# A change to a kernel

A Trainium2 kernel in raw Bass. Each change is traced through the code before it is run; then its result is given, and at the end why.

## The inputs

From the reference program:

~~~python
D_MODEL = 1024
BATCH = 1
SEQ = 256
DEPTH = 1
CHUNK = 64
Q_BLOCK = 128
MEM_LEN = 256
MEM_HEADS = 4
MEM_DIM = D_MODEL // MEM_HEADS
FOX_DIM = 64
FOX_W = D_MODEL // 4
FOX_HEADS = FOX_W // FOX_DIM
DIFF_QK_DIM = 32
DIFF_V_DIM = 2 * DIFF_QK_DIM
DIFF_W = D_MODEL // 4
DIFF_HEADS = DIFF_W // DIFF_V_DIM
HGRN_DIM = 128
HGRN_W = D_MODEL - FOX_W - DIFF_W
HGRN_HEADS = HGRN_W // HGRN_DIM
MIX_W = FOX_W + DIFF_W + HGRN_W
IN_SIZES = (FOX_W, FOX_W, FOX_W, FOX_HEADS, DIFF_W, DIFF_W, DIFF_W, HGRN_W, HGRN_W, HGRN_W, HGRN_W)
IN_W = sum(IN_SIZES)
N_EXPERTS = 16
N_GROUPS = 4
EXPERTS_PER_GROUP = N_EXPERTS // N_GROUPS
TOP_K = 2
EXPERT_FF = D_MODEL // 2
ALPHA = (2 * DEPTH) ** 0.25
BETA = (8 * DEPTH) ** -0.25
LN_EPS = 1e-5
DEPTH_2 = 2
HEAD_DIM = 64
N_SLOTS = D_MODEL // HEAD_DIM
A_HEADS = 8
A_LATENT = 128
IDX_HEADS = 8
IDX_DIM = 64
A_TOPK_MAX = 256
B_HEADS = 8
B_KV_HEADS = 2
B_WINDOW = 128
C_HEADS = 16
C_KV_HEADS = 2
CMP_BLOCK = 32
CMP_STRIDE = 16
SLC_BLOCK = 64
def setup_inputs(seed=0):
    out = dict(first_inputs(seed))
    for name, value in second_inputs(seed + 1).items():
        if name != "x":
            out[name + "_2"] = value
    return out
def setup_inputs(seed=0):
    import zlib
    import numpy as np
    out = dict(_drawn_inputs(seed))
    spreads = {}
    factors = {'lam_k2': 8.0,
     'diff_norm_g': 2.829,
     'hgrn_norm_g': 3.123,
     'ev_ckv_gain_2': 8.0,
     'ev_sinks_2': 64.0,
     'od_pe_k_2': 27.071,
     'od_pe_v_2': 4.287}
    for name, (base, spread) in spreads.items():
        noise = np.random.default_rng([zlib.crc32(name.encode()), seed]).standard_normal(out[name].shape)
        drawn = base * np.exp(spread * noise) if base else spread * noise
        out[name] = jnp.asarray(drawn.astype(out[name].dtype))
    for name, factor in factors.items():
        out[name] = (out[name] * factor).astype(out[name].dtype)
    return out
~~~

## The kernel

This version passes the check below. Parts that the changes do not touch are left out, as marked.

~~~python
import math
from contextlib import ExitStack
import numpy as np
import concourse.bass as bass
from concourse import mybir
ALU = mybir.AluOpType
ACT = mybir.ActivationFunctionType
AX = mybir.AxisListType
F32 = mybir.dt.float32
R32 = mybir.dt.float32r
P = 128
T = 256
TT = T // P
D = 1024
KT = D // P
# ... lines 16 to 22 left out
EPS = 1e-5
# ... lines 24 to 29 left out
E1, FF1 = 16, 512
E2, FF2 = 8, 3584
# ... lines 32 to 38 left out
def shape_constants():
    p = np.arange(P)
    q = np.arange(T)
    eye = np.eye(P)
# ... lines 43 to 129 left out
def two_block_kernel(nc, I, out):
    ctx = ExitStack()
    with ctx:
# ... lines 133 to 143 left out
        hT, hT_r = sb_rounded("hT", [P, KT, T])
        yT, yT_r = sb_rounded("yT", [P, KT, T])
        memT, memT_r = sb_rounded("memT", [P, KT, T])
        mkT, mkT_r = sb_rounded("mkT", [P, KT, T])
# ... lines 148 to 151 left out
        S, S_r = sb_rounded("S", [P, 3, TT, T])
# ... lines 153 to 158 left out
        eye, halves = const("eye"), const("halves")
# ... lines 160 to 167 left out
        def tiny(*shape):
            n = int(np.prod(shape))
            o = small_used[0]
            small_used[0] += n
            assert small_used[0] <= 1500, small_used
            v = small[:, o:o + n]
            names = " ".join("abcd"[:len(shape)])
            return v if len(shape) == 1 else v.rearrange(f"p ({names}) -> p {names}",
                                                         **{c: s for c, s in zip("abcd", shape)})
# ... lines 177 to 210 left out
        halves_mem, halves_hT, halves_yT = (hT_r, Region(0, arena_r).get(KT, T)), (yT_r, memT_r), (hT_r, memT_r)
# ... lines 212 to 214 left out
        xgT, xg_rows1 = Region(1536).get(KT, SLOTS), Region(11776).get(D)
# ... lines 216 to 218 left out
        xgT_hi, xgT_lo = rr.get(KT, SLOTS), rr.get(KT, SLOTS)
# ... lines 220 to 230 left out
        n_back = E2 - 1
# ... lines 232 to 235 left out
        mqT = Region().get(KT, T)
# ... lines 237 to 240 left out
        hid_all = S[:].rearrange("p a b c -> p (a b) c")
# ... lines 242 to 266 left out
        wff = tiny(KT, FOX_H)
        foxb = tiny(FOX_H)
        lamv = tiny(4, 32)
        dng, hng = tiny(1), tiny(1)
        rw1, rb1, rw2 = tiny(KT, E1), tiny(E1), tiny(KT, E2)
        ckvg = tiny(P)
        sinks = tiny(8)
        turned_at = small_used[0]
# ... lines 275 to 281 stand in the diff
        nmx, ssum, rsum, esink = tiny(NS, TT), tiny(NS, TT), tiny(NS, TT), tiny(NS, TT)
        nsinks = tiny(8)
        wi = tiny(TT, 8)
        css, cstd, crstd = tiny(TT), tiny(TT), tiny(TT)
        m8 = tiny(TT, 8)
        eps = tiny(1)
        csum, cmx = tiny(32), tiny(32)
        wuk, wuv, w2kv = sb("wuk", [P, 4, P]), sb("wuv", [P, 8, 64]), sb("w2kv", [P, 2, 64])
        tab = sb("tab", [BUCKETS + 1, 16])
        ohot = sb("ohot", [BUCKETS + 1, 3, ROW_W])
        rowbuf = PT[0:16].rearrange("p a b c -> p a (b c)")
# ... lines 293 to 299 stand in the diff
        route_slot, route_gate = tiny(TT, E1 + 1), tiny(TT, E1 + 1)
        route_count = tiny(TT, E1)
        gate_cols, gate_slot = tiny(3, TT, 2), tiny(1)
        crowded = ctx.enter_context(nc.sbuf_tensor("crowded", [P, 2], mybir.dt.int32))
        g3 = sb("g3", [P, TT, 48])
        F = [ctx.enter_context(nc.psum_tensor(f"psF{i}", [P, 512], F32)) for i in range(4)]
        B = [ctx.enter_context(nc.psum_tensor(f"psB{i}", [P, 512], F32)) for i in range(4)]
        def pair(bank, w=T):
            return bank[:, 0:2 * w].rearrange("p (a b) -> p a b", a=2)
# ... lines 309 to 321 left out
        proj_ready, proj_saved = sem("proj_ready"), sem("proj_saved")
# ... lines 323 to 330 left out
        to_act, from_act = sem("dve_to_act"), sem("act_to_dve")
# ... lines 332 to 341 left out
        layers = {"moe1": Layer("moe1", ("w1", "w3", "w2"), 2, E1, FF1, False),
                  "moe2": Layer("moe2", ("moe_w_gate_2", "moe_w_up_2", "moe_w_down_2"), 1, E2, FF2, True)}
# ... lines 344 to 363 left out
        def chunk(src, kt=KT, w=COLS, split=False):
# ... lines 365 to 385 left out
        def unit(stage, kind, args, dest, func=ACT.Copy, scale=1.0):
            units.append((stage, kind, args, dest, func, scale))
            if kind in ("T", "tok", "dup") and args[1] is not None:
                freed[args[1]] = (proj_ready, len(units))
            if kind == "hidden":
                freed[args[1][0]] = (part_used, args[0] + 1)
                freed[args[1][1]] = (proj_ready, len(units))
# ... lines 393 to 405 left out
        def transposes(stage, src, dst, norm=None):
# ... lines 407 to 413 left out
            for j in range(0, KT, 2):
                unit(stage, "tr", (src, j, norm), dst[:, j:j + 2, :])
        def project(stage, kind, x, src, dest, c0, n, func=ACT.Copy, scale=1.0, plain=0):
            for j in range(n):
                c = chunk(kxn(src)[:, :, c0 + j * COLS:c0 + (j + 1) * COLS], split=j >= plain)
                d = dest[:, 2 * j:2 * j + 2, :] if kind == "T" else dest[:, :, j * COLS:(j + 1) * COLS]
                unit(stage, kind, (x, c, KT, COLS, 0, COLS), d, func, scale)
        def residual(stage, src, kt=KT):
# ... lines 422 to 460 left out
        for a in range(2):
            unit("bias rows", "row", (a,), rowbuf[:, a, :])
        unit("parameters turned", "ptr", (), turned_params)
        transposes("ln0 transposed", h, hT, 0)
        w = I["w_in"][0]
        project("mix1", "T", hT, w, hfT, 2052, 2)
        unit("mix1", "tok", (hT, None, KT, FOX_H, 0, FOX_H), ffx)
        project("mix1", "T", hT, w, fqT, 0, 1, scale=0.125)
        project("mix1", "T", hT, w, fkT, 256, 1)
        project("mix1", "tok", hT, w, fv, 512, 1)
        project("mix1b", "T", hT, w, dqT, 772, 1, scale=32.0 ** -0.5)
        project("mix1b", "T", hT, w, dkT, 1028, 1)
        project("mix1b", "tok", hT, w, dv, 1284, 1)
        project("mix1b", "tok", hT, w, hi, 2564, 2)
        project("mix1b", "T", hT, w, hqT, 1540, 2, func=ACT.Silu)
        project("mix1b", "T", hT, w, hgT, 3076, 2, func=ACT.Silu)
# ... lines 477 to 479 left out
            unit("mean squares", "sumsq", (ones[:, 0:P], sqT[:, 2 * a:2 * a + 2, :], 1.0 / P),
                 Wlv[:, 0, 2 * a:2 * a + 2, :])
        residual("out1", I["w_out"][0])
        transposes("ln1 transposed", h, hT, 1)
        project("mem1 queries", "T", hT, I["mem_wq"][0], mqT, 0, 4, scale=1.0 / 16)
# ... lines 485 to 492 stand in the diff
        transposes("mem2 transposed", mem_tok, memT)
        for i in range(2):
            project("mem2 keys and values", "T", memT, I["xa_w_k_2"][i], xa_kv[i][0], 0, 2, plain=1 - i)
            project("mem2 keys and values", "tok", memT, I["xa_w_v_2"][i], xa_kv[i][1], 0, 2)
        for i in range(2):
            transposes(f"ln{3 * i + 3} transposed", h, hT, 3 * i + 3)
            if i == 0:
                w = I["ev_w_in_2"][0]
                c = chunk(kxn(w)[:, :, 512:640], w=128)
                unit("mix2", "tok", (hT, c, KT, 128, 0, 128), ckv)
                c = chunk(kxn(w)[:, :, 1152:1224], w=72)
                unit("mix2", "dup", (hT, c, KT, 72, 0, 1), kiT)
                unit("mix2", "tok", (hT, c, KT, 72, 64, 8), wi, ACT.Copy, 8.0 ** -0.5)
                project("mix2", "T", hT, w, qiT, 640, 2)
                for j in range(8):
                    unit("indexer", "idx", (j,), idx_act[:, j % 2], ACT.Relu, 0.125)
                project("mix2b", "T", hT, w, qaT, 0, 2)
                project("mix2b", "T", hT, w, qbT, 1224, 2, scale=0.125)
                c = chunk(kxn(w)[:, :, 1736:1992])
                unit("mix2b", "dup", (hT, c, KT, 256, 0, 2), kbT)
                unit("mix2b", "tok", (hT, c, KT, 256, 128, 128), vb)
# ... lines 514 to 519 left out
            else:
                w = I["od_w_in_2"][0]
                project("mix3", "T", hT, w, kvcT[:, :, 0:T], 1024, 1)
                def queries(name, j, n):
                    project(name, "T", hT, w, qcT[:, 2 * j:2 * j + 2 * n, :], COLS * j, n, scale=0.125)
# ... lines 525 to 533 left out
                unit("mix3 gates", "tok", (hT, c, KT, 48, 0, 48), g3, ACT.Sigmoid)
# ... lines 535 to 542 left out
                for c0, kd, vd in ((1280, ksT, vs), (1536, kwT, vw)):
                    c = chunk(kxn(w)[:, :, c0:c0 + 256])
                    unit("mix3 keys", "dup", (hT, c, KT, 256, 0, 2), kd)
                    unit("mix3 keys", "tok", (hT, c, KT, 256, 128, 128), vd)
# ... lines 547 to 550 left out
                residual("out3", I["od_w_out_2"][0])
            transposes(f"ln{3 * i + 4} transposed", h, hT, 3 * i + 4)
            project(f"xa{i} queries", "T", hT, I["xa_w_q_2"][i], mqT, 0, 2, scale=128.0 ** -0.5)
            residual(f"xa{i} out", I["xa_w_o_2"][i], 4)
            transposes(f"ln{3 * i + 5} transposed", h, hT, 3 * i + 5)
            if i == 0:
# ... lines 557 to 564 stand in the diff
        more_pt = {stage: Region(0 if stage == "mix2" else at + 3 * TT * T).get(2, TT, T) for stage, at in more_at.items()}
        maps, groups, map_span, bundles = [], [], {}, {}
        def attention(stage, items):
            m0, g0 = len(maps), len(groups)
            for members, dest in items:
# ... lines 570 to 575 left out
                groups.append((len(maps) - 1, dest))
# ... lines 577 to 584 left out
        def s_of(m):
            mp = maps[m]
            if mp["stage"] not in more_s:
                return S[:, mp["at"] % 3], mp["at"] % 3
            n = mp["at"] % NS
            return (S[:, n] if n < 3 else more_s[mp["stage"]][:, n - 3]), n
# ... lines 591 to 676 left out
        def experts_loop(fori, layer, unit, ahead=None):
# ... lines 678 to 707 left out
        def _(sp):
            sp.dma_start(mem_tok, I["mem"][0].rearrange("(t p) d -> p t d", p=P)).then_inc(mem_in, 16)
            sp.dma_start(eye, I["const_wide"][:, EYE]).then_inc(eye_in, 16)
# ... lines 711 to 784 left out
                def unit(u, begin, end):
                    for s in range(layer.per):
                        n = u * layer.per + s
                        where = "in"
                        if begin:
                            where = {0: "first", 1: "second"}.get(s, "in")
                        elif layer.per == 1 and u == 1:
                            where = "second"
                        for i in range(4 * layer.pieces):
                            load(u, s, n, i, where)
                        if not (begin and s == 0):
                            down(u if s else u - 1, (s - 1) % layer.per, n, where)
# ... lines 797 to 833 left out
        def _(pool):
# ... lines 835 to 875 left out
            pool.wait_ge(proj_saved, saved("mem1 values") - 1)
            load_gb(0)
            pool.wait_ge(proj_saved, saved("bias rows"))
# ... lines 879 to 901 left out
            pool.wait_ge(proj_saved, saved("mem2 keys and values") - 1)
# ... lines 903 to 932 left out
            for u in range(1, E2):
# ... lines 934 to 941 left out
            pool.wait_ge(moe2.q["slots_ready"], 2 * E2)
# ... lines 943 to 963 left out
        def _(pe):
            mm = nc.tensor.matmul
# ... lines 966 to 969 left out
            def parts(first, par, part):
                slot = 3 * par + part
                return (x.rearrange("p (a n) -> p a n", a=KT if part < 2 else 2) for x in (w_hi[slot], ring_r[:, slot]))
            def product(bank, x_hi_, x_lo_, w_hi_, w_lo_, start, stop, open_groups=False):
                x1, x2, w1, w2 = (v.bitcast(R32) for v in (x_hi_, x_lo_, w_hi_, w_lo_))
                mm(bank, x1, w1, start=start, stop=False, skip_group_check=open_groups)
                mm(bank, x1, w2, start=False, stop=False, skip_group_check=open_groups)
                return mm(bank, x2, w1, start=False, stop=stop, skip_group_check=open_groups)
# ... lines 978 to 989 left out
            def turned_pair(u, k):
                if u in behind_norm and k % 2 == 0:
                    pe.wait_ge(proj_saved, behind_norm[u] + 1 + k // 2)
            def emit(u):
                stage, kind, args, dest, _, _ = units[u]
# ... lines 995 to 999 left out
                if before is not None and before > 0:
                    pe.wait_ge(proj_saved, before)
# ... lines 1002 to 1011 left out
                elif kind == "T" and args[1] in split_no:
                    whi, wlo = split_weights(args[1])
                    for j in range(2):
                        cols = slice(P * j, P * j + P)
                        for k in range(KT):
                            pair_ready(of, k)
                            last = product(bank[:, T * j:T * j + T], whi[:, k, cols], wlo[:, k, cols], x_hi_[:, k, :],
                                           x_lo_[:, k, :], k == 0, k == KT - 1)
                elif kind == "tok" and args[1] in split_no:
                    whi, wlo = split_weights(args[1])
                    for t in range(TT):
                        rows = slice(P * t, P * t + P)
                        for k in range(KT):
                            pair_ready(of, k)
                            last = product(bank[:, COLS * t:COLS * t + COLS], x_hi_[:, k, rows], x_lo_[:, k, rows],
                                           whi[:, k, :], wlo[:, k, :], k == 0, k == KT - 1)
                elif kind == "T":
                    x, c, kt, w, _, _ = args
                    wt = weights(c)
                    for j in range(2):
                        for k in range(kt):
                            last = mm(bank[:, T * j:T * j + T], wt[:, k, P * j:P * j + P], x[:, k, :],
                                      start=(k == 0), stop=(k == kt - 1))
                elif kind == "tok":
                    x, c, kt, w, c0, n = args
                    wt = weights(c) if c is not None else wff
                    for t in range(TT):
                        for k in range(kt):
                            if t == 0:
                                turned_pair(u, k)
                            last = mm(bank[:, n * t:n * t + n], x[:, k, P * t:P * t + P], wt[:, k, c0:c0 + n],
                                      start=(k == 0), stop=(k == kt - 1))
                elif kind == "dup":
                    x, c, kt, w, c0, groups_ = args
                    wt = weights(c)
                    for g in range(groups_):
                        for k in range(kt):
                            for b in range(2):
                                last = mm(bank[64 * b:64 * b + 64, T * g:T * g + T], wt[:, k, 64 * g:64 * g + 64],
                                          x[:, k, :], start=(k == 0), stop=(k == kt - 1))
                elif kind == "tr":
                    src, j0, _ = args
                    for j in range(2):
# ... lines 1055 to 1069 stand in the diff
                        last = nc.tensor.transpose(bank[:, 64 + 72 * k:136 + 72 * k], norm_rows[0:72, k], eye[0:72, 0:72])
                elif kind == "ctr":
                    for t in range(TT):
                        last = nc.tensor.transpose(bank[:, P * t:P * t + P], ckv[:, t, :], eye)
                elif kind == "pctr":
                    for a in range(2):
                        for t in range(TT):
                            blk = Pc[:, args[0], t, 4 * a:4 * a + 4, :].rearrange("p a b -> p (a b)")
                            last = nc.tensor.transpose(bank[:, T * a + P * t:T * a + P * t + P], blk, eye)
                elif kind == "row":
                    last = mm(bank[0:16, :], tab[:], ohot[:, args[0], :], start=True, stop=True)
                elif kind == "cum":
                    for t in range(TT):
                        for st in range(TT):
                            src, n = args
                            last = mm(bank[:, n * t:n * t + n], tri[:, st, P * t:P * t + P], src[:, st, :],
                                      start=(st == 0), stop=(st == TT - 1))
                elif kind == "sumsq":
                    lhs, sq, _ = args
                    last = mm(bank[:, :], lhs, sq.rearrange("p a b -> p (a b)"), start=True, stop=True)
                elif kind == "uk":
                    for a in range(2):
                        j = args[0] + 2 * a
                        last = mm(bank[:, T * a:T * a + T], wuk[half(j), j // 2, :], qaT[half(j), j // 2, :],
                                  start=True, stop=True)
                elif kind == "idx":
                    j = args[0]
                    for t in range(TT):
                        last = mm(bank[:, T * t:T * t + T], qiT[half(j), j // 2, P * t:P * t + P], kiT[half(j), :],
                                  start=True, stop=True)
                elif kind == "uv":
                    for a in range(2):
                        last = mm(bank[64 * a:64 * a + 64, 0:T], wuv[:, 2 * args[0] + a, :],
                                  olatT[:, 2 * args[0] + a, :], start=True, stop=True)
                elif kind == "cb":
                    for t in range(TT):
                        for n in range(N_CMP):
                            o = 255 + P * t - 16 * n - 31
                            last = mm(bank[:, 16 * (N_CMP * t + n):16 * (N_CMP * t + n) + 16], ohot[:, 2, o:o + P],
                                      tab[:], start=True, stop=True)
                elif kind == "hidden":
                    br, cs = args
                    out = bank[:, 0:256].rearrange("p (h c) -> p h c", h=2)
                    for j in range(16):
                        wt = weights(cs[j // 8]).rearrange("p (h j) c -> p h j c", h=2) if j % 8 == 0 else wt
                        for g in range(2):
                            last = mm(out[64 * g:64 * g + 18], kvcT[half(g), br, j:T + 32:16], wt[half(g), :, j % 8, :],
# ... lines 1117 to 1119 left out
                elif kind == "join":
                    rows = slice(64 * args[0], 64 * args[0] + 18)
                    for br in range(2):
                        for k in range(2):
                            last = mm(bank[:, 32 * br:32 * br + N_CMP], cmp_parts[rows, br, P * k:P * k + P],
                                      joined[rows, k, :], start=(k == 0), stop=(k == 1))
                elif kind == "kc":
                    for g in range(2):
                        for b in range(2):
                            last = mm(bank[64 * b:64 * b + 64, 32 * g:32 * g + 32], w2kv[:, 0, :], geluT[:, 0, g, :],
                                      start=True, stop=True)
                elif kind == "vc":
                    for g in range(2):
                        for b in range(4):
                            last = mm(bank[32 * b:32 * b + 32, 64 * g:64 * g + 64], geluT[:, 1, g, :], w2kv[:, 1, :],
# ... lines 1135 to 1139 left out
            def stay_warm(bank, n):
                for _ in range(n):
                    mm(bank[:, 0:T], eye, const("tri")[:, 0:T], start=True, stop=True)
            def turn_normed(norm, behind=None):
# ... lines 1144 to 1150 left out
                for t in range(TT):
# ... lines 1152 to 1154 left out
                    for u in range(u0, u0 + 4):
                        if t == 0 and u < u0 + 2:
                            pe.wait_ge(proj_saved, u - 1)
# ... lines 1158 to 1160 left out
                        for j in range(2):
                            last = nc.tensor.transpose(proj_bank(u)[:, T * j + P * t:T * j + P * t + P],
                                                       src[:, t, P * (j0 + j):P * (j0 + j) + P], eye)
# ... lines 1164 to 1450 left out
                def unit(u, begin, end):
                    for s in range(per):
                        step(u, s, begin, end)
# ... lines 1454 to 1520 left out
            pe.wait_ge(proj_saved, saved("mem1 transposed"))
# ... lines 1522 to 1525 left out
            run("bias rows")
# ... lines 1527 to 1534 left out
            pe.wait_ge(proj_saved, saved("forget sums"))
# ... lines 1536 to 1543 left out
            pe.wait_ge(proj_saved, saved("mem1 queries"))
# ... lines 1545 to 1548 left out
            run("router1")
            run("compressed bias")
# ... lines 1551 to 1555 left out
            pe.wait_ge(proj_saved, saved("mem2 transposed"))
            run("mem2 keys and values")
            for i in range(2):
                turn_normed(3 * i + 3)
                if i == 0:
                    run("mix2")
                    pe.wait_ge(proj_saved, saved("mix2"))
                    run("indexer")
                    run("mix2b")
                    pe.wait_ge(proj_saved, saved("mix2b"))
# ... lines 1566 to 1568 left out
                    pe.wait_ge(proj_saved, saved("latent keys"))
                    attend("mix2")
                    run("latent out")
                    pe.wait_ge(proj_saved, saved("latent out"))
                    add("out2")
                else:
                    run("mix3")
                    pe.wait_ge(proj_saved, saved("mix3"))
# ... lines 1577 to 1582 left out
                    pe.wait_ge(proj_saved, saved("compressed value parts"))
                    run("compress joined")
                    run("mix3 third queries")
                    pe.wait_ge(proj_saved, saved("compress joined"))
# ... lines 1587 to 1589 left out
                    pe.wait_ge(proj_saved, saved("mix3 last queries"))
                    for t in range(TT):
                        a = add_span("compressed logits")[0] + t
                        pe.wait_ge(res_added, a - 3)
                        for jj in range(8):
                            last = mm(F[a % 4][:, 32 * jj:32 * jj + 32], qcT[:, jj, P * t:P * t + P], kcT[:, jj // 4, :],
# ... lines 1596 to 1601 left out
                    pe.wait_ge(proj_saved, saved("compressed probs"))
# ... lines 1603 to 1606 left out
                pe.wait_ge(proj_saved, saved(f"xa{i} queries"))
# ... lines 1608 to 1610 left out
                if i == 1:
                    run("router2")
# ... lines 1613 to 1618 left out
        def _(act):
            step = Tally(act, act_step)
            asked = [0]
            ap_ = nc.scalar.activation
            def request():
                asked[0] += 1
                act.wait_ge(to_act, asked[0])
            def answer(ins):
# ... lines 1627 to 1636 stand in the diff
                    _, kt, w = chunks[c]
                    act.wait_ge(w_in[slot_of[c]], ready_at[c])
                    if hi_before[c] is not None:
                        act.wait_ge(*freed[hi_before[c]])
                    ap_(ring_r[:, hi_slot[c], 0:kt * w].bitcast(R32), ring[:, slot_of[c], 0:kt * w], ACT.Copy)\
# ... lines 1642 to 1660 left out
            def save_unit(u):
                    _, kind, args, dest, func, scale = units[u]
                    bank = proj_bank(u)
                    act.wait_ge(proj_ready, u + 1)
                    if kind == "tr" and args[2] is not None:
                        for j in range(2):
                            col = slice(args[1] + j, args[1] + j + 1)
                            ins = ap_(dest[:, j, :], bank[:, T * j:T * j + T], ACT.Identity,
                                      bias=bias_T[:, args[2], col], scale=gain_T[:, args[2], col])
                    elif kind in ("T", "tr", "pctr", "uk"):
                        ins = ap_(dest, pair(bank), func, scale=scale)
                    elif kind == "tok":
                        ins = ap_(dest, pair(bank, args[5]), func, scale=scale)
                    elif kind == "dup":
                        ins = ap_(dest, pair(bank) if args[5] == 2 else bank[:, 0:T], func, scale=scale)
                    elif kind == "ptr":
                        ins = ap_(dest, bank[:, 0:208], func)
                    elif kind in ("ctr", "uv"):
                        ins = ap_(dest, bank[:, 0:T], func)
                    elif kind == "idx":
                        if args[0] >= 2:
                            act.wait_ge(idx_used, args[0] - 1)
# ... lines 1683 to 1692 stand in the diff
                        step.did(ap_(dest, pair(bank), ACT.Ln, bias=eps, scale=args[2]))
                        step.wait()
                        ins = ap_(dest, dest, ACT.Exp, scale=-0.5)
                    elif kind == "cb":
                        for par in range(2):
# ... lines 1698 to 1700 left out
                    elif kind == "hidden":
                        for base in (0, 64):
                            ins = ap_(dest[base:base + 18], bank[base:base + 18, 0:256], func)
                    elif kind == "join":
                        ins = ap_(dest, bank[:, 0:64].rearrange("p (a c) -> p a c", a=2)[:, :, 0:N_CMP], func)
                    elif kind == "kc":
                        for b in range(2):
                            rows = slice(64 * b, 64 * b + 64)
                            ins = ap_(dest[rows, :, 16 * b:16 * b + 16],
                                      bank[rows, 0:64].rearrange("p (a b) -> p a b", a=2)[:, :, 0:16], func)
                    elif kind == "vc":
                        ins = ap_(dest, bank[:, 0:128].rearrange("p (a b) -> p a b", a=2), func)
                    ins.then_inc(proj_saved, 1)
            def exps(m):
                mp, (buf, n) = maps[m], s_of(m)
                act.wait_ge(max_ready, m + 1)
                if "mask" not in mp:
                    src, sign = pair(F[mp["at"] % 4]), 1.0
# ... lines 1719 to 1722 left out
                if "sink" in mp:
                    j = mp["sink"]
                    ap_(esink[:, n], nmx[:, n], ACT.Exp, bias=sinks[:, j:j + 1])
                for t in range(TT):
                    w = keys_of(m, t)
                    ins = ap_(buf[:, t, 0:w], src[:, t, 0:w], ACT.Exp, bias=nmx[:, n, t:t + 1], scale=sign,
# ... lines 1729 to 1736 left out
            def save_group(g):
                last, dest = groups[g]
                act.wait_ge(pv_done, last + 1)
                bank = B[g % 2]
                src = pair(bank) if len(dest.shape) == 3 else bank[:, 0:T]
                ap_(dest, src, ACT.Copy).then_inc(o_saved, 1)
# ... lines 1743 to 1820 left out
                def unit(u, begin, end):
                    for s in range(per):
                        step(u, s, begin and s == 0, end and s == per - 1, end)
                    if direct and not begin:
                        act.wait_ge(y_out, u * 16)
# ... lines 1826 to 1876 left out
            act.wait_ge(proj_saved, saved("parameters turned"))
# ... lines 1878 to 1880 left out
            for u in range(*span("mix1")):
                save_one(u)
                if u == forget:
                    request()
                    answer(ap_(lame, lams, ACT.Exp))
# ... lines 1886 to 1891 left out
                elif u == forget + 1:
                    answer(ap_(ffe, ffe, ACT.Ln, bias=1.0))
                    step.did(ap_(bcT, hkT, ACT.Ln, bias=1.0))
                    step.wait()
                elif u == forget + 2:
                    answer(ap_(hkT, hfT, ACT.Sigmoid, scale=-1.0))
# ... lines 1898 to 1910 left out
            for a in range(2):
                act.wait_ge(hg_pv, 2 + a)
                answer(ap_(oT[:, 2 * a:2 * a + 2, :], pair(B[a]), ACT.Copy))
            squares = range(*span("mean squares"))
            for u in squares:
                act.wait_ge(proj_ready, u + 1)
                step.did(ap_(units[u][3], pair(proj_bank(u)), ACT.Ln, bias=eps, scale=units[u][2][2]))
            step.wait()
            for u in squares:
                ap_(units[u][3], units[u][3], ACT.Exp, scale=-0.5).then_inc(proj_saved, 1)
# ... lines 1921 to 1931 left out
            save("router1")
# ... lines 1933 to 1935 left out
            save("compressed bias")
# ... lines 1937 to 1942 left out
            for i in range(2):
# ... lines 1944 to 1948 left out
                if i == 0:
# ... lines 1950 to 1952 left out
                    for u in range(first, end):
# ... lines 1954 to 1957 left out
                        if u == first + 2:
                            request()
                            answer(ap_(cstd, css, ACT.Sqrt))
# ... lines 1961 to 1966 left out
                else:
# ... lines 1968 to 1982 left out
                    answer(ap_(pc, pc, ACT.Exp))
# ... lines 1984 to 2000 left out
                if i == 1:
                    save("router2")
# ... lines 2003 to 2005 left out
                    e = route[:, 16:32]
                    answer(ap_(e, e, ACT.Exp))
                    save("count2")
                    routed_layer(layers["moe2"], lambda: first_sum(layers["moe2"], ALPHA2))
                else:
# ... lines 2011 to 2017 stand in the diff
            step = Tally(dve, dve_step)
            answered = [0]
            def ask(ins):
                ins.then_inc(to_act, 1)
                answered[0] += 1
            def answer():
                dve.wait_ge(from_act, answered[0])
            def do(ins):
                step.did(ins)
                step.wait()
            norms = [0]
            def sums(src, j):
                for t in range(TT):
                    ins = V.bn_stats(stats[:, t, j, :], src[:, t, COLS * j:COLS * j + COLS])
# ... lines 2032 to 2056 left out
            def inputs_turned(stage, transposed, x, halves_):
                for i in range(len(input_pairs[stage][1])):
                    dve.wait_ge(proj_saved, span(transposed)[0] + i + 1)
                    input_pair(stage, i, x, halves_)
            def inputs_attended(stage, i, group):
                dve.wait_ge(o_saved, group + 1)
                input_pair(stage, i, yT, halves_yT)
            def last_norm():
                for t in range(TT):
# ... lines 2066 to 2073 stand in the diff
                    answer()
                    do(V.reciprocal(rstd[:, t:t + 1], std[:, t:t + 1]))
                    V.scalar_tensor_tensor(out=h[:, t], in0=h[:, t], scalar=rstd[:, t:t + 1], in1=gb[:, 1],
                                           op0=ALU.mult, op1=ALU.add).then_inc(ln_done, 1)
            def scale_normed(src, t, cut):
# ... lines 2079 to 2086 stand in the diff
                    scale_normed(h, t, cut)
            def layer_norm(src=None, ahead=None, stage=None, behind=None, alpha=None):
                n = norms[0]
                norms[0] += 1
                if src is not None:
                    for j in range(D // COLS):
                        ins = sums(src, j)
# ... lines 2094 to 2101 stand in the diff
                        scale_normed(src, t, cut)
                if ahead is not None:
                    ahead()
                if stage is not None:
                    inputs_turned(stage, f"ln{n} transposed", hT, halves_hT)
# ... lines 2107 to 2121 left out
            def add(stage, alpha, behind=None):
                a0, a1 = add_span(stage)
                for a in range(a0, a1 - 1):
# ... lines 2125 to 2127 left out
                    V.scalar_tensor_tensor(out=hs, in0=hs, scalar=alpha, in1=pair(F[a % 4]), op0=ALU.mult,
# ... lines 2129 to 2136 left out
                for t in range(TT):
# ... lines 2138 to 2148 left out
                    do(V.bn_stats(stats[:, t, j, :], h[:, t, cols]))
# ... lines 2150 to 2153 left out
            def score_bundle(bundle):
                for m in bundle:
                    mp, (buf, n) = maps[m], s_of(m)
                    bank = pair(F[mp["at"] % 4])
# ... lines 2158 to 2224 left out
            def chosen(src, groups_, n, k, lower, rank, sel):
                shape = [P, groups_, n, n]
                gt = route[:, 400:400 + groups_ * n * n].rearrange("p (g j i) -> p g j i", j=n, i=n)
                ge = route[:, 600:600 + groups_ * n * n].rearrange("p (g j i) -> p g j i", j=n, i=n)
# ... lines 2229 to 2255 left out
            def place(sel, n_exp, n):
                dve.wait_ge(proj_saved, saved(f"count{n}"))
# ... lines 2258 to 2268 left out
            def route1():
# ... lines 2270 to 2273 left out
                dve.wait_ge(proj_saved, saved("router1"))
# ... lines 2275 to 2292 left out
            def route2():
# ... lines 2294 to 2298 left out
                dve.wait_ge(proj_saved, saved("router2"))
# ... lines 2300 to 2316 left out
            def dense_tokens():
                for a in range(4):
                    cut = slice(2 * a, 2 * a + 2)
                    dve.wait_ge(proj_saved, span("ln5 transposed")[0] + a + 1)
                    V.tensor_copy(x_hi[:, cut].bitcast(R32), hT[:, cut]).then_inc(tokens_hi, 1)
# ... lines 2322 to 2458 left out
                def unit(u, begin, end):
                    for s in range(per):
                        step(u, s, begin, end)
# ... lines 2462 to 2534 left out
            V.memset(eps, EPS).then_inc(y_added, CREDIT)
# ... lines 2536 to 2551 left out
            for u in range(*span("mix1")):
                if chunk_done(u) is not None:
                    weight_lows(chunk_done(u))
                if u == forget:
                    dve.wait_ge(proj_saved, forget)
# ... lines 2557 to 2561 left out
                elif u == forget + 1:
                    dve.wait_ge(from_act, answered[0] - 1)
# ... lines 2564 to 2588 left out
            dve.wait_ge(proj_saved, saved("forget sums"))
# ... lines 2590 to 2594 left out
            for lv in range(len(LEVELS) + 1):
                if lv == 6:
                    dve.wait_ge(proj_saved, saved("differential squares"))
# ... lines 2598 to 2623 left out
            for a in range(2):
                heads, blocks = slice(2 * a, 2 * a + 2), slice(4 + 2 * a, 6 + 2 * a)
                dve.wait_ge(proj_saved, span("mean squares")[0] + a + 1)
# ... lines 2627 to 2644 left out
            for u in range(first, end):
                if chunk_done(u) is not None:
                    weight_lows(chunk_done(u))
                if u == first + 2:
                    dve.wait_ge(proj_saved, first + 1)
# ... lines 2650 to 2653 left out
            for i in range(2):
                if i == 0:
# ... lines 2656 to 2661 left out
                    for j in range(8):
                        dve.wait_ge(proj_saved, span("indexer")[0] + j + 1)
# ... lines 2664 to 2684 left out
                    for k in range(2):
                        dve.wait_ge(proj_saved, span("latent out")[0] + 2 * k + 2)
                        input_pair("out2", 2 + k, yT, halves_yT)
                    add("out2", ALPHA2)
                else:
# ... lines 2690 to 2692 left out
                    dve.wait_ge(proj_saved, saved("mix3 gates"))
# ... lines 2694 to 2753 left out
def kernel(**inputs):
# ... lines 2755 to 2757 left out
    arrays, args = {}, {}
    named = dict(inputs)
    named["const_wide"], named["const_rows"] = CONST_WIDE, CONST_ROWS
    for name, a in named.items():
        a = np.ascontiguousarray(a)
        arrays[f"in_{name}_dram"] = a
        args[name] = nc.dram_tensor(f"in_{name}_dram", a.shape, mybir.dt.from_np(a.dtype), kind="ExternalInput").ap()
# ... lines 2765 to 2768 left out
~~~

## The check

Each version is built for the chip and then run in the instruction-level simulator with its race detector on. The run must end, and the outputs must be finite and agree with the reference within bounds. A version can fail by a data race, a semaphore race, a deadlock, NaN or inf, wrong values, a read of memory that it has not written, or a refusal by the build. The simulator fills memory that was never written with NaN and refuses most reads of bytes that still belong to an earlier tile.

## Change 1, to the kernel above

~~~diff
--- before.py
+++ after.py
@@ -275,7 +275,7 @@
         peT = tiny(2, 32)
         gain_T, bias_T = tiny(9, KT), tiny(9, KT)
         turned_params = small[:, turned_at:small_used[0]]
-        stats, mvar, veps, std, rstd = tiny(TT, 4, 6), tiny(TT, 2), tiny(TT), tiny(TT), tiny(TT)
+        stats, mvar, std, rstd = tiny(TT, 4, 6), tiny(TT, 2), tiny(TT), tiny(TT)
         ffx = tiny(TT, FOX_H)
         ffa, ffe, nlogf, cumq = tiny(TT, FOX_H), tiny(TT, FOX_H), tiny(TT, FOX_H), tiny(TT, FOX_H)
         lamp, lams, lame, neglam = tiny(2, 32), tiny(2), tiny(2), tiny(2)
@@ -293,7 +293,6 @@
         rows_dram = nc.dram_tensor("bias_rows", (16, 2, ROW_W), F32, kind="Internal").ap()
         ones = sb("ones", [P, T])
         route = S[:].rearrange("p a b c -> p (a b c)")[:, 0:1000]
-        route_rows = S[:].rearrange("p a b c -> p (a b c)")[:, 1024:1024 + T]
         at_slots = Slots(S[:].rearrange("p a b c -> p (a b c)")[:, 1280:1536], 0)
         slot_base, slot_id, gate_of, same_id = (at_slots.get(n) for n in (E2, TT * E2, TT * E2, TT * E2))
         two_back, back_gate, gate_sum = (at_slots.get(n) for n in (4, 4, TT))
@@ -485,8 +484,7 @@
         residual("mem1 out", I["mem_wo"][0])
         transposes("ln2 transposed", h, hT, 2)
         route_in = route[:, 0:TT * E1].rearrange("p (a b) -> p a b", a=TT)
-        unit("router1", "held", (rw1, E1), route_rows[0:E1])
-        unit("router1", "back", (E1,), route_in, ACT.Sigmoid)
+        unit("router1", "scores", (rw1, E1), route_in, ACT.Sigmoid)
         unit("compressed bias", "cb", (), bcmp)
         unit("count1", "cum", (route_gate[:, :, 0:E1], E1), route_count)
         routed("moe1")
@@ -557,8 +555,7 @@
                 experts("dense", FF_DENSE // COLS)
                 in_part[0] = 3
             else:
-                unit("router2", "held", (rw2, E2), route_rows[0:E2])
-                unit("router2", "back", (E2,), route[:, 0:TT * E2].rearrange("p (a b) -> p a b", a=TT))
+                unit("router2", "scores", (rw2, E2), route[:, 0:TT * E2].rearrange("p (a b) -> p a b", a=TT))
                 unit("count2", "cum", (route_gate[:, :, 0:E2], E2), route_count[:, :, 0:E2])
                 routed("moe2")
         more_s = {stage: Region(at).get(3, TT, T) for stage, at in more_at.items()}
@@ -1055,15 +1052,14 @@
                         for t in range(TT):
                             last = nc.tensor.transpose(bank[:, T * j + P * t:T * j + P * t + P],
                                                        src[:, t, P * (j0 + j):P * (j0 + j) + P], eye)
-                elif kind == "held":
-                    for k in range(KT):
-                        turned_pair(u, k)
-                        last = mm(bank[0:args[1], 0:T], args[0][:, k, :], hT[:, k, :], start=(k == 0), stop=(k == KT - 1))
-                elif kind == "back":
-                    pe.wait_ge(proj_saved, u)
+                elif kind == "scores":
+                    w, n = args
                     for t in range(TT):
-                        last = nc.tensor.transpose(bank[:, args[0] * t:args[0] * t + args[0]],
-                                                   route_rows[0:args[0], P * t:P * t + P], eye[0:args[0], 0:args[0]])
+                        for k in range(KT):
+                            if t == 0:
+                                turned_pair(u, k)
+                            last = mm(bank[:, n * t:n * t + n], hT[:, k, P * t:P * t + P], w[:, k, :],
+                                      start=(k == 0), stop=(k == KT - 1))
                 elif kind == "ptr":
                     for k in range(2):
                         nc.tensor.transpose(bank[:, 32 * k:32 * k + 32], pe_rows[0:32, k], eye[0:32, 0:32])
@@ -1627,10 +1623,10 @@
                 ins.then_inc(from_act, 1)
             def root():
                 request()
-                answer(ap_(std, veps, ACT.Sqrt))
+                answer(ap_(std, mvar[:, :, 1], ACT.Sqrt, bias=eps))
             def half_root(t):
                 request()
-                answer(ap_(std[:, t:t + 1], veps[:, t:t + 1], ACT.Sqrt))
+                answer(ap_(std[:, t:t + 1], mvar[:, t, 1:2], ACT.Sqrt, bias=eps))
             highs = [0]
             def weight_highs(x, most=None):
                 for c in halves_after(highs[0], x)[:most]:
@@ -1683,10 +1679,8 @@
                         ins = ap_(dest, pair(bank), func, scale=scale)
                     elif kind == "row":
                         ins = ap_(dest, bank[0:16, :], func)
-                    elif kind == "held":
-                        ins = ap_(dest, bank[0:args[1], 0:T], func)
-                    elif kind == "back":
-                        ins = ap_(dest, pair(bank, args[0]), func)
+                    elif kind == "scores":
+                        ins = ap_(dest, pair(bank, args[1]), func)
                     elif kind == "cum":
                         ins = ap_(dest, pair(bank, args[1]), func, scale=scale)
                     elif kind == "sumsq":
@@ -2011,7 +2005,7 @@
                     expert_steps("dense")
             for t in range(TT):
                 request()
-                answer(ap_(std[:, t:t + 1], veps[:, t:t + 1], ACT.Sqrt))
+                answer(ap_(std[:, t:t + 1], mvar[:, t, 1:2], ACT.Sqrt, bias=eps))
         @block.vector
         def _(dve):
             V = nc.vector
@@ -2066,8 +2060,8 @@
                     for j in range(D // COLS):
                         ins = V.bn_stats(stats[:, t, j, :], acc_of["moe2"][:, t, COLS * j:COLS * j + COLS])
                     do(ins)
-                    do(V.bn_aggr(mvar[:, t, :], stats[:, t].rearrange("p a b -> p (a b)")))
-                    ask(V.tensor_scalar(veps[:, t:t + 1], mvar[:, t, 1:2], EPS, None, ALU.add))
+                    ask(V.bn_aggr(mvar[:, t, :], stats[:, t].rearrange("p a b -> p (a b)")))
+                    dve.wait_ge(to_act, answered[0])
                     dve.wait_ge(gb_in, 32 * (norms[0] + 1))
                     V.scalar_tensor_tensor(out=h[:, t], in0=acc_of["moe2"][:, t], scalar=mvar[:, t, 0:1], in1=gb[:, 0],
                                            op0=ALU.subtract, op1=ALU.mult)
@@ -2079,8 +2073,7 @@
                 V.tensor_scalar(h[:, t, cut], src[:, t, cut], mvar[:, t, 0:1], rstd[:, t:t + 1],
                                 ALU.subtract, ALU.mult).then_inc(normed_half, 1)
             def norm_half(t):
-                do(V.bn_aggr(mvar[:, t, :], stats[:, t].rearrange("p a b -> p (a b)")))
-                ask(V.tensor_scalar(veps[:, t:t + 1], mvar[:, t, 1:2], EPS, None, ALU.add))
+                ask(V.bn_aggr(mvar[:, t, :], stats[:, t].rearrange("p a b -> p (a b)")))
                 answer()
                 do(V.reciprocal(rstd[:, t:t + 1], std[:, t:t + 1]))
                 for cut in (slice(0, D),) if t == 0 else (slice(0, D // 2), slice(D // 2, D)):
@@ -2094,8 +2087,7 @@
                     do(ins)
                     for t in range(TT):
                         ins = V.bn_aggr(mvar[:, t, :], stats[:, t].rearrange("p a b -> p (a b)"))
-                    do(ins)
-                    ask(V.tensor_scalar(veps, mvar[:, :, 1], EPS, None, ALU.add))
+                    ask(ins)
                     answer()
                     do(V.reciprocal(rstd, std))
                     for t, cut in ((0, slice(0, D)), (1, slice(0, D // 2)), (1, slice(D // 2, D))):
~~~

### Trace

1. Hunks, in order.
- `veps` leaves the `small` allocations. The tiles after `mvar` move down by TT = 2 fp32 elements. `turned_params` ends before them.
- `route_rows` (S columns 1024 to 1279) is removed.
- "router1": two units, `held` and `back`, become one `scores` unit with args `(rw1, E1)`, dest `route_in` and Sigmoid.
- "router2": the same, with `(rw2, E2)` and the default Copy.
- PE `emit`: `scores` multiplies hT by w straight into token rows. The `pe.wait_ge(proj_saved, u)` of `back` is gone.
- ACT `root`, `half_root` and the final loop: Sqrt reads `mvar` with `bias=eps`.
- ACT `save_unit`: a `scores` branch with `pair(bank, args[1])`.
- DVE `last_norm`, `norm_half`, `layer_norm`: `ask` sits on `bn_aggr`, the `tensor_scalar` goes, and `last_norm` gains `dve.wait_ge(to_act, answered[0])`.

2. Are the Sqrt operands legal and of matching shape? `mvar = tiny(TT, 2)` is [128, 2, 2], so `mvar[:, :, 1]` is [128, 2] with step 2 elements, and `std` is [128, 2]. `mvar[:, t, 1:2]` is [128, 1] against `std[:, t:t + 1]`. `eps = tiny(1)` is a [128, 1] fp32 pointer operand. The Trainium skill's ScalarE page gives `func(scale * in + bias)` with a per-partition bias, so the result is sqrt(var + 1e-5). That is what the old add followed by Sqrt produced.

3. Who writes `eps` before the first root? `V.memset(eps, EPS).then_inc(y_added, CREDIT)` runs on VectorE at the top level, before `for u in range(*span("mix1"))`. The first root serves ln0, whose transposes must precede mix1. The exact call of that first `layer_norm` falls in left-out lines, either in the block just after the memset (16 lines) or in the one before it. Placed after the memset, its `bn_aggr` carries the `to_act` increment and is later in VectorE's FIFO than the memset. ACT waits in `request()` for that increment, so the memset is ordered before the read. The printed lines do not show which block holds the call. This is the largest open point of the norm change.

4. Does `ask(ins)` in `layer_norm` publish both variances? The loop issues `bn_aggr` for t = 0 and t = 1, and `ins` is the second. The increment fires when the second completes. The queue is FIFO and both go through the same pipeline, so the first has completed as well. The old code also signalled only the last of the pair, through `do(ins)`, before reading both columns. ACT then reads columns 1 of both tokens, with nothing outstanding.

5. Does VectorE read its own `mvar` too early? In `layer_norm` and `norm_half`, `answer()` waits for `from_act`, which ACT raises only after `request()` saw `to_act`, so `bn_aggr` is complete. `do(V.reciprocal(...))` follows before `scale_normed` reads `mvar[:, t, 0:1]`. In `last_norm` the subtract of `mvar[:, t, 0:1]` comes before `answer()`. There the added `dve.wait_ge(to_act, answered[0])` stands between the two. Say N asks came before: for t = 0 the wait is for N + 1, for t = 1 it is N + 2. `ask` increments by 1, and each earlier ask has been counted in `answered[0]`. Only the shown VectorE `ask` increments the semaphore and nothing printed clears it, so no other increment can meet the wait.

6. Does a later `bn_aggr` overwrite `mvar` while ACT still reads it? In the final loop t = 0 and t = 1 use different columns. Across norms, each `answer()` waits for the Sqrt's own increment. The count of requests per norm is unchanged: one for `root`, one for each `half_root`, one per t at the end. The pairing of asks and answers is unchanged, and no deadlock arises from it. Stats inputs are still fenced by `do(ins)` or `do(V.bn_stats(...))` before the aggregation.

7. Router shapes, router1: for t = 0, k = 0, stationary `hT[:, 0, 0:128]` is [128, 128] and moving `rw1[:, 0, :]` is [128, 16]. The output is `bank[:, 0:16]`, start true. k = 3 accumulates. k = 7 stops. For t = 1 the stationary is `hT[:, k, 128:256]` and the output `bank[:, 16:32]`. For router2 n = 8, so the columns are 0:8 and 8:16. The contraction is over the 128 partitions in both operands, giving token-by-expert scores as the old transpose of expert-by-token did. All operands are fp32 as before, so no precision is dropped.

8. Does the start at t = 1 damage t = 0? By the PSUM page, `first_mm` clears bits over the whole bank's quadrants but not the data. The t = 0 group has already issued its stop at k = 7, and none of its matmuls follow. Columns 0:16 keep their sums, so the two groups never stay open together.

9. Is hT ready? `turned_pair(u, k)` runs at t = 0 for every k. For k = 0, 2, 4, 6 it waits for `behind_norm[u] + 1 + k // 2`, hence offsets +1, +2, +3, +4, which are the four saved transpose units. t = 1 begins after all of them. The second row half of each pair is written by the same ACT save, since a `tr` unit saves `pair`-wide T = 256 columns for each j.

10. What went with the removed `back` wait? It ordered the PE read of `route_rows` after the ACT save of `held`. Both accesses are gone. Reuse of the new unit's bank is guarded by the general `if before is not None and before > 0` wait, whose computation is left out. The ACT save waits `proj_ready` at u + 1, and VectorE waits `proj_saved` at `saved("router1")` and `saved("router2")`. Those are symbolic, so one fewer unit shifts them consistently.

11. Do later units depend on the old numbering? After router1 every unit number falls by 1, and after router2 by 2, so bank parity flips between the two routers. Printed waits use `span`, `saved`, `u` or `len(units)`. `proj_bank` and the use of banks by the expert layers are left out. A fixed-parity assumption there cannot be seen.

12. Does the new kind fall into the `freed` bookkeeping? `unit` tests `kind in ("T", "tok", "dup")`; `scores` is not among them, so `args[1]` = 16 is not taken for a chunk number. `save_unit` uses `pair(bank, 16)`, that is `bank[:, 0:32]` as [128, 2, 16], matching `route_in`. Router2 gives [128, 2, 8]. The dest lies in S columns 0:32 and 0:16, the same bytes the `back` unit wrote, after the same `proj_ready` kind of wait. Slots at 1280 do not move.

13. Weighing: no printed line gives a fault. The riskiest new access is ACT's read of `eps` and `mvar` in the first root. It closes through the `to_act` increment on `bn_aggr` behind the memset in VectorE's FIFO, provided ln0 follows the memset. The remaining risk is hidden bank parity after the shift in unit numbers. The forecast is a pass.

Verdict before the run: it passes the check (chance of passing: 83 in 100).

### Result

The version deadlocked.

~~~text
DeadlockException: Deadlock detected!
simulate(): machine quiescent with 6 timeline(s) still parked — deadlock:
  Core 0: DVE waits for an instruction of its own.
  The program has branches, so an instruction said to be still to come may never run.
  Core 0: DVE is stuck at I-22998 (EventSemaphore, just before kernel.py:2066): dve_to_act (Sem147) is 23 and must be >= 25. DVE I-23009 (BNStatsAggregate, kernel.py:2063) would add 1, but comes 8 instructions after this wait, on the same engine.
  Core 0: ACT is stuck at I-18494 (Activation, kernel.py:2008): dve_to_act (Sem147) is 23 and must be >= 24. DVE I-23009 (BNStatsAggregate, kernel.py:2063) would add 1, but comes 8 instructions after I-22998, where DVE is stuck.
  Core 0: PE is stuck at I-23025 (EventSemaphore, just after kernel.py:1445): barrier_Pool_Activation_PE_DVE_SP_release (Sem97) is 0 and must be >= 1. PL I-23032 (EventSemaphore) would add 4, but comes 1 instruction after I-23031, where PL is stuck.
  Core 0: SP is stuck at I-2917 (DMACopy, kernel.py:828): ln_done (Sem124) is 9 and must be >= 10. DVE I-23003 (TensorScalarPtr, kernel.py:2070) would add 1, but comes 3 instructions after I-22998, where DVE is stuck; 1 more instruction would add to it.
  Core 0: PL is stuck at I-23031 (EventSemaphore, just after kernel.py:945): barrier_Pool_Activation_PE_DVE_SP_gather (Sem96) is 1 and must be >= 4. SP I-23028 (Drain, just after kernel.py:828) would add 1, but comes 3 instructions after I-2917, where SP is stuck; 2 more instructions would add to it.
~~~

## Trying a fix

VectorE waits at I-22998 for `dve_to_act` >= 25 while it holds 23. That is the added `dve.wait_ge(to_act, answered[0])` in `last_norm` at t = 0. ACT waits for 24 in the final loop, so its t = 0 request, 23, was met; the next increment, I-23009, is the t = 1 `bn_aggr`, behind the stuck wait. Hence `answered[0]` is 25 after 23 increments. It counts replies on `from_act`, not asks: ACT's loop over `hg_pv` calls `answer(...)` twice without `request()`. Likely VectorE counts these two in left-out lines. Step 5 took the two counts as equal. A repair must order `bn_aggr` before the subtract that reads `mvar[:, t, 0:1]`. `answer()` waits on the matching semaphore, as in `norm_half`; subtracting a fixed 2 would be fragile. No other printed wait compares `to_act` with `answered[0]`.

~~~diff
--- before.py
+++ after.py
@@ -2062,9 +2062,8 @@
                     do(ins)
                     ask(V.bn_aggr(mvar[:, t, :], stats[:, t].rearrange("p a b -> p (a b)")))
-                    dve.wait_ge(to_act, answered[0])
+                    answer()
                     dve.wait_ge(gb_in, 32 * (norms[0] + 1))
                     V.scalar_tensor_tensor(out=h[:, t], in0=acc_of["moe2"][:, t], scalar=mvar[:, t, 0:1], in1=gb[:, 0],
                                            op0=ALU.subtract, op1=ALU.mult)
-                    answer()
                     do(V.reciprocal(rstd[:, t:t + 1], std[:, t:t + 1]))
                     V.scalar_tensor_tensor(out=h[:, t], in0=h[:, t], scalar=rstd[:, t:t + 1], in1=gb[:, 1],
~~~

ACT raises `from_act` only after its Sqrt, which follows the increment by `bn_aggr`, so the moved `answer()` makes `mvar` ready for the subtract. ACT needs nothing from VectorE after the ask, so no cycle arises. `do(V.reciprocal(...))` still stands between the write of `h` and its second read. No count or space changes. The run had reached the last norm; what remains is a hidden mismatch of values or a late race, which seems small. Chance of passing: 92 in 100.

The patched version passed the check.

The run confirms that the moved `answer()` ends the deadlock and that the outputs pass; the patched version was not run on a chip. The fault is cured with more order than needed: the subtract needs only `bn_aggr`, yet it now waits for ACT's Sqrt as well, so their overlap is given up. The rest of the change stays. `answered[0]` does count asks, since the printed `ask` adds 1 to it; the two counts beyond the asks must be added in lines that are left out. That they stand for the two replies behind `hg_pv` remains a guess: the printed `answer(...)` calls at `forget + 1` and `forget + 2` have no request directly before them either.

## Why change 1 failed

The target of a wait for a count must be one that its own semaphore can reach without any increment that comes only after the wait. In the code, `answer()` uses `answered[0]` as a target on `from_act`, and the message confirms that `to_act` runs behind it. Before the change, `do(V.bn_aggr(...))` ordered the `mvar` read through VectorE's own step semaphore, and no printed wait of VectorE was on `to_act`. A chip would hang too: the semaphore never reaches the target.

The trace in hindsight. Step 5 went wrong. It took N as the asks before and wrote "for t = 0 the wait is for N + 1", then added "each earlier ask has been counted in `answered[0]`". That holds, but the converse was needed: that nothing else is counted there. The name and its use in `answer()`, `dve.wait_ge(from_act, answered[0])`, tie it to `from_act`. On ACT, `request()` and `answer(ins)` are separate, and the two `answer(...)` calls behind `hg_pv` have no request directly before them. Listing the printed answers against the requests would have raised the doubt that the totals of the two semaphores differ, before the run.

Step 6 left the gap open. "The pairing of asks and answers is unchanged" says nothing about the new wait, which compares `to_act` with the other counter. Its "no deadlock arises from it" holds for that pairing alone. Step 13 then ranked the `eps` read as riskiest and passed over the only added wait. The router steps named no fault, and the patched version keeps that rewrite.

To carry over. When a change adds a wait that takes its target from an existing Python counter, check that its value at the wait equals the number of increments of that very semaphore that the wait is meant to cover. To do so, list the calls that raise each semaphore and every place that raises the counter, unrequested answers included.
